# A change to a kernel

A Trainium2 kernel in raw Bass. Each change is traced through the code before it is run; then its result is given, and at the end why.

## The inputs

From the reference program:

~~~python
D_MODEL = 1024
BATCH = 1
SEQ = 512
DEPTH = 2
DEC_BATCH = 8
DEC_SEQ = 16
PAST_LEN = 128
CHUNK = 64
N_A = DEPTH // 2
N_B = DEPTH - N_A
GLA_HEADS = 4
GLA_DK = D_MODEL // 2 // GLA_HEADS
GLA_DV = D_MODEL // GLA_HEADS
GLA_RANK = 16
GLA_TAU = 16.0
GLA_BLOCK = 16
QK_W = GLA_HEADS * GLA_DK
V_W = GLA_HEADS * GLA_DV
GLA_IN = 2 * QK_W + 2 * V_W + GLA_RANK
ATT_HEADS = 16
ATT_KV_HEADS = 2
ATT_GROUP = ATT_HEADS // ATT_KV_HEADS
HEAD_DIM = D_MODEL // ATT_HEADS
KV_W = ATT_KV_HEADS * HEAD_DIM
WINDOW = 128
D_FF = 2816
CONV_W = 3
EPS = 1e-6
kernel_name = 'yoco_gla_swa_sink_convffn_stream_step'
_drawn_inputs = setup_inputs
def setup_inputs(seed: int = 0) -> dict:
    key = jax.random.key(seed)
    ks = jax.random.split(key, 32)
    f32 = jnp.float32
    def nrm(k, shape, scale=1.0):
        return jax.random.normal(k, shape, f32) * scale
    win_rows = min(WINDOW, PAST_LEN)
    return {
        'x_prompt': nrm(ks[0], (BATCH, SEQ, D_MODEL)),
        'x_sample': nrm(ks[1], (DEC_BATCH, DEC_SEQ, D_MODEL)),
        'state_gla': nrm(ks[2], (N_A, DEC_BATCH, GLA_HEADS, GLA_DK, GLA_DV)),
        'cache_k': nrm(ks[3], (DEC_BATCH, win_rows, ATT_KV_HEADS, HEAD_DIM)),
        'cache_v': nrm(ks[4], (DEC_BATCH, win_rows, ATT_KV_HEADS, HEAD_DIM)),
        'state_ffn_conv': nrm(ks[5], (DEPTH, DEC_BATCH, CONV_W - 1, 2 * D_FF)),
        'norm_mix': 1.0 + nrm(ks[6], (DEPTH, D_MODEL), 0.05),
        'norm_ffn': 1.0 + nrm(ks[7], (DEPTH, D_MODEL), 0.05),
        'norm_kv': 1.0 + nrm(ks[8], (D_MODEL,), 0.05),
        'norm_final': 1.0 + nrm(ks[9], (D_MODEL,), 0.05),
        'gla_w_in': nrm(ks[10], (N_A, D_MODEL, GLA_IN), D_MODEL ** -0.5),
        'gla_w_g2': nrm(ks[11], (N_A, GLA_RANK, QK_W), GLA_RANK ** -0.5),
        'gla_b_g2': nrm(ks[12], (N_A, QK_W), 0.1),
        'gla_g_onorm': 1.0 + nrm(ks[13], (N_A, GLA_DV), 0.05),
        'gla_w_out': nrm(ks[14], (N_A, V_W, D_MODEL), V_W ** -0.5),
        'w_kv': nrm(ks[15], (D_MODEL, 2 * KV_W), D_MODEL ** -0.5),
        'att_w_q': nrm(ks[16], (N_B, D_MODEL, ATT_HEADS * HEAD_DIM), D_MODEL ** -0.5),
        'att_sinks': nrm(ks[17], (N_B, ATT_HEADS), 1.0),
        'att_w_o': nrm(ks[18], (N_B, ATT_HEADS * HEAD_DIM, D_MODEL), (ATT_HEADS * HEAD_DIM) ** -0.5),
        'ffn_w_up': nrm(ks[19], (DEPTH, D_MODEL, 2 * D_FF), D_MODEL ** -0.5),
        'ffn_conv_w': nrm(ks[20], (DEPTH, CONV_W, 2 * D_FF), CONV_W ** -0.5),
        'ffn_conv_b': nrm(ks[21], (DEPTH, 2 * D_FF), 0.02),
        'ffn_w_down': nrm(ks[22], (DEPTH, D_FF, D_MODEL), D_FF ** -0.5),
    }
def setup_inputs(seed=0):
    import zlib
    import numpy as np
    out = dict(_drawn_inputs(seed))
    spreads = {}
    factors = {'att_sinks': 8.0, 'ffn_conv_b': 2.986}
    for name, (base, spread) in spreads.items():
        noise = np.random.default_rng([zlib.crc32(name.encode()), seed]).standard_normal(out[name].shape)
        drawn = base * np.exp(spread * noise) if base else spread * noise
        out[name] = __import__('jax').numpy.asarray(drawn.astype(out[name].dtype))
    for name, factor in factors.items():
        out[name] = (out[name] * factor).astype(out[name].dtype)
    return out
~~~

## The kernel

This version passes the check below. Parts that the changes do not touch are left out, as marked.

~~~python
from contextlib import ExitStack
import concourse.bass as bass
from concourse import mybir
ALU = mybir.AluOpType
ACT = mybir.ActivationFunctionType
AX = mybir.AxisListType
F32 = mybir.dt.float32
F32R = mybir.dt.float32r
BF16 = mybir.dt.bfloat16
D = 1024
SEQ = 512
NS, SL = 8, 16
T = SEQ + NS * SL
KT = D // 128
TT = T // 128
HALF = T // 2
H, DK, DV, RANK = 4, 128, 256, 16
# ... lines 18 to 26 left out
def build(nc, A, O):
    ctx = ExitStack()
    with ctx:
# ... lines 30 to 45 left out
        def sem(name):
            return ctx.enter_context(nc.semaphore(name))
        x_area, xs_area = area(4 * KT * T), area(8 * KT * T)
        X = at("x_res", [128, KT, T], F32, x_area)
# ... lines 50 to 60 left out
        ident = sb("ident", [128, 128])
        ones = sb("ones", [128, 128])
        RB = sb("rstd_cols", [128, T])
        RT = sb("rstd_rows", [128, TT])
        ss_area = area(4 * T)
        SS = at("sum_sq", [128, T], F32, ss_area)
# ... lines 67 to 101 left out
        LA = at("log_gate", [128, H, T], F32, x_area)
        M16 = at("carry16", [128, T], BF16, x_area + 4 * H * T)
        M128 = at("carry128", [128, T], BF16, x_area + 4 * H * T + 2 * T)
        B16 = at("cum16", [128, T], F32, x_area + 4 * H * T + 4 * T)
        B128 = at("cum128", [128, T], F32, x_area + 4 * H * T + 8 * T)
# ... lines 107 to 134 left out
        TLC = fb("tail_cols", [128, NIT, 4, 18])
# ... lines 136 to 151 left out
        VC = at("cache_v", [128, NS, KVH, HD], F32, DRAW_AREA)
        VS = at("v_shifted", [128, TT - 1, KVH, HD], F32, k_area)
        NFB = at("norm_final_rows", [128, D], F32, xs_area + 4 * KT * T)
        FSQ = at("final_squares", [128, D], F32, e_area + 12 * KT * T - 8 * T)
        YO = at("y_rows", [128, TT, D], F32, xs_area)
        PS = ctx.enter_context(nc.psum_tensor("ps", [128, 8, 512], F32))
        XSP = nc.dram_tensor("x_spill", [128, KT, T], F32, kind="Internal").ap()
# ... lines 159 to 164 stand in the diff
        full = sem("full")
        free = sem("free")
        x_free = sem("x_free")
        hi_done = sem("hi_done")
        lo_done = sem("lo_done")
        dhi = sem("dhi")
        dlo = sem("dlo")
        xh_done = sem("xh_done")
        xl_done = sem("xl_done")
        sq_done = sem("sq_done")
        ss_done = sem("ss_done")
        rt_sq = sem("rt_sq")
        rstd = sem("rstd")
# ... lines 178 to 181 left out
        cum = sem("cum")
# ... lines 183 to 185 left out
        s_mn = sem("s_mn")
        s_la = sem("s_la")
# ... lines 188 to 253 left out
        T_GL, T_KQ, T_VR, T_WO = 0, 2, 10, 26
# ... lines 255 to 264 left out
        U_C, U_X, U_RS, U_GL, U_KQ, U_Z = 0, 1, 9, 10, 12, 20
        X_SLOTS, RS_SLOT, GL_SLOT = (2, 3, 0), 2, 1
# ... lines 267 to 277 left out
        STATS_READ = [0, U_GL + 2, U_F[0] + 3, U_Q + 1]
# ... lines 279 to 291 left out
        def unit(u, n=HALF):
# ... lines 293 to 297 left out
        def round_tile(act, n0, i=0, inc=1):
# ... lines 299 to 301 left out
            act.activation(WH[:, n0 % 4, :, :], WRAW[:, p0 % 2, :, half:half + 128],
                           ACT.Copy).then_inc(hi_done, inc)
        def rest_tile(v, n0, i=0, inc=1):
            p0 = n0 // 2
            half = (n0 % 2) * 128
            v.wait_ge(hi_done, n0 + 1 + 4 * i)
            v.tensor_tensor(WL[:, n0 % 4, :, :], WRAW[:, p0 % 2, :, half:half + 128],
                            f32(WH[:, n0 % 4, :, :]), ALU.subtract).then_inc(lo_done, inc)
        def fm_tile(pe, n0, u0, i=0, wstep=4, ustep=4, fresh=None, release=False):
            pe.wait_ge(lo_done, n0 + 1 + wstep * i)
            if u0 >= 4:
                pe.wait_ge(free, u0 - 3 + ustep * i)
            for k in range(KT):
                if fresh is not None:
                    pe.wait_ge(xl_done, fresh + k + 1)
                for a, (w, x) in enumerate(((WH, XH), (WH, XL), (WL, XH))):
                    for f in range(2):
                        mm = pe.matmul(PS[:, 2 * (u0 % 4) + f, 0:HALF], w[:, n0 % 4, k, :],
                                       x[:, k, f * HALF:(f + 1) * HALF],
                                       start=(k == 0 and a == 0), stop=(k == KT - 1 and a == 2))
                if release and k < KT - 1:
                    mm.then_inc(x_free, 1)
            mm.then_inc(full, 1)
        def fm_half(pe, n0, u0, f, ks=range(KT)):
            for k in ks:
                for a, (w, x) in enumerate(((WH, XH), (WH, XL), (WL, XH))):
                    mm = pe.matmul(PS[:, 2 * (u0 % 4) + f, 0:HALF], w[:, n0 % 4, k, :],
                                   x[:, k, f * HALF:(f + 1) * HALF],
                                   start=(k == 0 and a == 0), stop=(k == KT - 1 and a == 2))
            return mm
        def tm_unit(pe, n0, u0, groups, i=0, fresh=None, release=False):
            pe.wait_ge(lo_done, n0 + 2 + 4 * i)
            pe.wait_ge(free, u0 - 3 + 8 * i)
            for f, t in enumerate(groups):
                for k in range(KT):
                    if fresh is not None:
                        pe.wait_ge(xl_done, fresh + k + 1)
# ... lines 339 to 345 left out
        def stat_cols(pe, u, norm):
            pe.wait_ge(ss_done, (KT + 1) * norm)
            pe.wait_ge(free, u - 3)
            for f in range(2):
                mm = pe.matmul(PS[:, 2 * (u % 4) + f, 0:HALF], ones[:, :], SS[:, f * HALF:(f + 1) * HALF],
# ... lines 351 to 358 left out
        def root_cols(act, u):
            act.wait_ge(full, u + 1)
            act.activation(halves(RB[:, :]), unit(u), ACT.Sqrt, bias=eps[:, 0:1], scale=1.0 / D).then_inc(rt_sq, 1)
# ... lines 362 to 369 left out
        def invert(v, count):
            v.wait_ge(rt_sq, count + 1)
            v.reciprocal(RB[:, :], RB[:, :]).then_inc(rstd, 1)
        def round_x(act, k, vec):
            act.activation(XH[:, k, :], X[:, k, :], ACT.Copy, scale=NW[:, vec + k:vec + k + 1]).then_inc(xh_done, 1)
        def rest_x(v, k, vec, base):
            v.wait_ge(xh_done, base + k + 1)
            v.scalar_tensor_tensor(out=XL[:, k, :], in0=X[:, k, :], scalar=NW[:, vec + k:vec + k + 1],
                                   in1=f32(XH[:, k, :]), op0=ALU.mult, op1=ALU.subtract).then_inc(xl_done, 1)
        def square_x(act, k, norm, k2=None, i=0):
# ... lines 380 to 382 left out
            x = X[:, k, :] if k2 is None else X[:, bass.ds(k2, 1), :].rearrange("p a t -> p (a t)")
            act.activation(SQ[:, k % 2, :], x, ACT.Square).then_inc(sq_done, 1)
        def add_and_resplit(v, n0, u0, vec, base):
            for j in range(KT - 1):
                add_x(v, j, u0 + j)
                rest_tile(v, n0 + 4 + j)
# ... lines 389 to 392 left out
            rest_tile(v, n0 + 4 + KT - 1)
# ... lines 394 to 406 left out
        def clear_sums(pool, norm):
            pool.wait_ge(full, STATS_READ[norm])
            pool.memset(SS[:, :], 0.0).then_inc(ss_done, 1)
        def add_squares(pool, k, norm, i=0):
# ... lines 411 to 413 left out
            pool.tensor_tensor(SS[:, :], SS[:, :], SQ[:, k % 2, :], ALU.add).then_inc(ss_done, 1)
        def add_x(v, m, u0, i=0, ustep=12, inc=1):
            v.wait_ge(full, u0 + 1 + ustep * i)
            v.tensor_tensor(halves(X[:, m, :]), halves(X[:, m, :]), unit(u0), ALU.add).then_inc(free, inc)
# ... lines 418 to 424 left out
        def ffn_pe(pe, L):
            t0, u0 = T_F[L], U_F[L]
            def up(js, us, base, i0, i, first):
                for j, u in zip(js, us):
                    fm_tile(pe, t0 + 4 * i0 + j, u0 + base + u, i, 4, 12, fresh=XLF[L] if first and j == 0 else None)
                    if first and j == 0:
                        stat_cols(pe, u0 + 2, NORM_F[L])
            def down(base, us, i0, i):
                for m, u in enumerate(us):
# ... lines 434 to 438 left out
                    for k in range(2):
                        for a, (wt, y) in enumerate(((DH, YH), (DH, YL), (DL, YH))):
                            for f in range(2):
                                mm = pe.matmul(PS[:, 2 * (w % 4) + f, 0:HALF], wt[:, k, 128 * m:128 * m + 128],
                                               y[:, k, f * HALF:(f + 1) * HALF],
                                               start=(k == 0 and a == 0), stop=(k == 1 and a == 2))
                    mm.then_inc(full, 1)
            def last_down(base):
                n = NIT * (L + 1)
                for ms, k in ((range(4), 0), (range(4), 1), (range(4, 8), None)):
                    for m in ms:
# ... lines 450 to 454 left out
                        for kk in ([k] if k is not None else [0, 1]):
                            for a, (wt, y) in enumerate(((DH, YHF), (DH, YLF), (DL, YHF))):
                                for f in range(2):
                                    mm = pe.matmul(PS[:, 2 * (w % 4) + f, 0:HALF], wt[:, kk, 128 * m:128 * m + 128],
                                                   y[kk][:, f * HALF:(f + 1) * HALF],
# ... lines 460 to 475 left out
            for n in range(NIT):
                b = 2 * (u0 % 4) + n // 8
                pe.transpose(PS[:, b, 64 * (n % 8):64 * (n % 8) + 64], STR[:, n, :], ident[0:64, 0:64])
            for c in range(4):
                o = 64 * (NIT - 8) + 2 * FT * c
                mm = pe.transpose(PS[:, b, o:o + 2 * FT], CRAW[:, c, :], ident[0:2 * FT, 0:2 * FT])
            mm.then_inc(full, 1)
            step(0, 0, True)
            with pe.Fori(0, NIT - 2) as i:
# ... lines 485 to 488 left out
            for q, ns in enumerate(TAILS):
                u = u0 + FFN_UNITS - 2 + q
                pe.wait_ge(free, u - 3)
                for j, n in enumerate(ns):
                    mm = pe.transpose(PS[0:72, 2 * (u % 4) + j // 4, 128 * (j % 4):128 * (j % 4) + 128],
                                      TLC[:, n, :, :].rearrange("p a b -> p (a b)"), ident[:, :])
                mm.then_inc(full, 1)
        def ffn_dve(v, L, last, nextvec, nextx):
            t0, u0 = T_F[L], U_F[L]
            def evac(j, u, i, i0, first):
                w = u0 + u
                if first and j == 0:
                    invert(v, RC[NORM_F[L]])
                    v.wait_ge(rstd, RC[NORM_F[L]] + 1)
# ... lines 503 to 512 left out
                nb = SEQ - HALF
                v.tensor_tensor(UB[:, j, 2:2 + HALF], PS[:, b, 0:HALF], RB[:, 0:HALF], ALU.mult)
                v.tensor_tensor(UB[:, j, 2 + HALF:2 + SEQ], PS[:, b + 1, 0:nb], RB[:, HALF:SEQ], ALU.mult)
                v.tensor_tensor(UB[:, j, SEQ + 2:CW].rearrange("p (s c) -> p s c", s=NS)[:, :, 2:2 + SL],
                                PS[:, b + 1, nb:HALF].rearrange("p (s c) -> p s c", s=NS),
                                RB[:, SEQ:T].rearrange("p (s c) -> p s c", s=NS), ALU.mult).then_inc(free, inc)
            def tile_col(j, i0, i):
                return (FT if j >= 2 else 0) + j % 2 + 2 * i0 + 2 * i
            def conv_taps(j, i0, i):
# ... lines 522 to 524 left out
                v.scalar_tensor_tensor(out=CB[:, j, :], in0=UB[:, j, 1:1 + CC], scalar=CWT[:, 1, bass.ds(c, 1)],
                                       in1=CB[:, j, :], op0=ALU.mult, op1=ALU.add).then_inc(conv, 1)
                v.wait_ge(conv, 2 * n + 1 + 8 * i)
                v.scalar_tensor_tensor(out=CB[:, j, :], in0=UB[:, j, 2:2 + CC], scalar=CWT[:, 2, bass.ds(c, 1)],
                                       in1=CB[:, j, :], op0=ALU.mult, op1=ALU.add).then_inc(conv, 1)
            def gate(j, i0, i):
# ... lines 531 to 533 left out
                v.tensor_tensor(Y[:, j, 0:SEQ], CB[:, j, 0:SEQ], CB[:, 2 + j, 0:SEQ], ALU.mult)
                a = CB[:, j, SEQ:CC].rearrange("p (s c) -> p s c", s=NS)[:, :, 2:2 + SL]
                b = CB[:, 2 + j, SEQ:CC].rearrange("p (s c) -> p s c", s=NS)[:, :, 2:2 + SL]
                v.tensor_tensor(Y[:, j, SEQ:T].rearrange("p (s c) -> p s c", s=NS), a, b, ALU.mult).then_inc(y_done, 1)
# ... lines 538 to 547 left out
            def gate_tiles(i0, i, first, ahead):
                b = fu(i0)
                for j, u in zip((0, 1), fpos(first)[0]):
                    evac(j, b + u, i, i0, first)
                    if ahead:
                        rest_tile(v, t0 + 4 * i0 + j + 4, i)
# ... lines 554 to 615 left out
        def ffn_act(act, L, last, nextvec, nextnorm):
# ... lines 617 to 625 left out
            def round_y(j, i0, i):
                act.wait_ge(y_done, 2 * (NIT * L + i0) + j + 1 + 2 * i)
                hi = YHF[j][:, :] if i0 == NIT - 1 else YH[:, j, :]
                act.activation(hi, Y[:, j, :], ACT.Copy).then_inc(yh, 1)
            def round_down(c, i0, i):
                act.activation(DH[:, :, 256 * c:256 * c + 256], DRAW[:, :, 256 * c:256 * c + 256],
                               ACT.Copy).then_inc(dhi, 1)
# ... lines 633 to 679 left out
        def ffn_pool(pool, L):
            u0 = U_F[L]
            def gather(jj, w, i0, i):
                pool.wait_ge(free, w + 1 + 12 * i)
                a = slice(2 * jj, 2 * jj + 2)
                to = TLC[:, bass.ds(i0 + i, 1), a, :].rearrange("p o a c -> p (o a) c")
# ... lines 686 to 715 left out
        def ffn_sp(sp, L):
            t0 = T_F[L]
            def step(i0, i):
                for q in range(2):
                    p0 = t0 // 2 + 2 * i0 + q
                    sp.wait_ge(lo_done, 2 * p0 - 2 + 4 * i)
# ... lines 722 to 732 left out
        def later_piece(sp, p):
            w, c = later[p]
            sp.wait_ge(lo_done, 2 * p - 2)
# ... lines 736 to 781 left out
        def att_pe(pe):
# ... lines 783 to 796 left out
            for j in range(1, 4):
                fm_tile(pe, T_AQ + j, u_q(j))
            for g in range(KVH):
                u = U_KT + g
                pe.wait_ge(free, u - 3)
                for t in range(TT):
                    mm = pe.transpose(PS[:, 2 * (u % 4) + t // 4, 128 * (t % 4):128 * (t % 4) + 128],
                                      KD[:, t, g, :, :].rearrange("p a d -> p (a d)"), ident[:, :])
                mm.then_inc(full, 1)
            pe.wait_ge(s_cache, 16 * 4)
            for g in range(KVH):
                u = U_KC + g
                pe.wait_ge(free, u - 3)
                for s in range(NS):
                    mm = pe.transpose(PS[:, 2 * (u % 4) + s // 4, 128 * (s % 4):128 * (s % 4) + 128],
                                      KCR[:, s, g, :, :].rearrange("p a d -> p (a d)"), ident[:, :])
# ... lines 813 to 841 left out
            def transposes(n):
# ... lines 843 to 849 left out
                if n >= NPR:
                    for j in range(4):
                        for x, k in enumerate((WIN, SL)):
                            mm = pe.transpose(PS[0:k, prob_bank(x), 128 * j:128 * j + 128],
                                              probs(n, WIN * x + (WIN + SL) * j, k), ident[:, :])
                else:
                    w = keys_of(n)
                    w0, w1 = key_parts(n)
                    for j in range(4 if w0 else 0):
                        mm = pe.transpose(PS[:, prob_bank(0), 128 * j:128 * j + 128],
                                          probs(n, w * j + (CH * (j % 2) if w1 else 0), 128), ident[:, :])
                    for y in range(2 if w1 else 0):
                        mm = pe.transpose(PS[:, prob_bank(1), 128 * y:128 * y + 128],
                                          probs(n, 2 * w * y + (128 if w0 else 0), 128), ident[:, :])
# ... lines 864 to 902 left out
            for j in range(4, 8):
                fm_tile(pe, T_AQ + j, u_q(j))
                if j == 6:
                    scores(0)
            for n in range(1, NATT + 3):
                if n < NATT:
                    scores(n)
                if n == NATT + 1:
                    pe.wait_ge(lo_done, T_AO + 1)
                    pe.wait_ge(a_ex, NATT - 1)
                    pe.wait_ge(a_ol, 2 * HALF // CH)
                    fm_half(pe, T_AO, U_AO, 0)
# ... lines 915 to 918 left out
            pe.wait_ge(lo_done, T_AO + 2)
            pe.wait_ge(a_ex, NATT)
            fm_half(pe, T_AO + 1, U_AO + 1, 0)
            pe.wait_ge(a_ol, NATT)
            for j in range(2):
                fm_half(pe, T_AO + j, U_AO + j, 1).then_inc(full, 1)
            for j in range(2, KT):
                fm_tile(pe, T_AO + j, U_AO + j, release=j == KT - 1)
# ... lines 927 to 960 left out
        def att_dve(v):
            v.wait_ge(rt_sq, RC[2] + 1)
            v.reciprocal(RT[:, :], RT[:, :]).then_inc(rstd, 1)
            v.wait_ge(rstd, RC[2] + 1)
            for j, groups in enumerate(TMU):
                u = U_KV + j
                v.wait_ge(full, u + 1)
                if j == 1:
                    v.wait_ge(rt_sq, RC[2] + 2)
                    for k in range(KT):
                        rest_x(v, k, V_MIX + KT, XF[0] + 2 * KT)
                for f, t in enumerate(groups):
                    k = PS[:, 2 * (u % 4) + f, 0:KVH * HD].rearrange("p (g d) -> p g d", g=KVH)
                    vv = PS[:, 2 * (u % 4) + f, KVH * HD:256].rearrange("p (g d) -> p g d", g=KVH)
                    for dup in range(2):
                        v.tensor_scalar(KD[:, t, :, dup, :], k, RT[:, t:t + 1], None, ALU.mult)
                    o = V4[:, :, :] if t == TT - 1 else VP[:, t, :, :]
                    mm = v.tensor_scalar(o, vv, RT[:, t:t + 1], None, ALU.mult)
                mm.then_inc(free, 2 if j == 2 else 1)
            for n in (T_AQ + 2, T_AQ + 3):
                rest_tile(v, n)
# ... lines 982 to 984 left out
            for half in range(2):
                rows = slice(CH * half, CH * half + CH)
                v.tensor_scalar(SKP[rows, :].rearrange("p (m e) -> p m e", e=2),
                                SKB[rows, :].rearrange("p (m f e) -> p m f e", f=2, e=2)[:, :, half, :], -1.0, None, ALU.mult)
            v.tensor_tensor(SKT[:, :], SKB[:, :], HB[:, :], ALU.mult).then_inc(sink_v, 1)
            v.wait_ge(sink_v, 1)
            v.tensor_reduce(SKR[:, :], SKT[:, :].rearrange("p (g h) -> p g h", g=KVH), AX.X, ALU.add,
                            negate=True).then_inc(sink_v, 1)
            def maxima(n):
# ... lines 994 to 1005 left out
                v.tensor_reduce(m, sc, AX.X, ALU.max, negate=True).then_inc(a_chain, 1)
# ... lines 1007 to 1010 left out
            def normalise(n):
                b = n % 2
                v.wait_ge(a_ex, n + 1)
                v.tensor_tensor(ES[:, b, :], ES[:, b, :], SE[:, b, :], ALU.add).then_inc(a_sum, 1)
                v.wait_ge(a_sum, 2 * n + 1)
                v.reciprocal(ES[:, b, :], ES[:, b, :]).then_inc(a_sum, 1)
# ... lines 1017 to 1019 left out
                v.tensor_tensor(p, p, ES[:, b, :].rearrange("p (j k) -> p j k", k=1).to_broadcast([128, 4, w]), ALU.mult)                    .then_inc(a_p, 1)
# ... lines 1021 to 1032 left out
            v.reciprocal(RB[:, :], RB[:, :]).then_inc(rstd, 1)
            v.wait_ge(rstd, RC[2] + 2)
            for j in range(KT):
# ... lines 1036 to 1051 left out
                v.scalar_tensor_tensor(out=QF[:, j // 2, :, j % 2, :].rearrange("p (a c) q -> p a c q", a=2),
                                       in0=unit(u_q(j)).rearrange("p a (c q) -> p a c q", q=CH),
                                       scalar=HD ** -0.5, in1=RB[:, :].rearrange("p (a c q) -> p a c q", a=2, q=CH),
                                       op0=ALU.mult, op1=ALU.mult).then_inc(free, 1)
                if j < KT - 1:
                    rest_tile(v, T_AQ + 4 + j)
            v.wait_ge(free, U_AO)
            for n in range(1, NATT + 4):
                if n < NATT:
                    maxima(n)
                if n == 3:
                    rest_tile(v, T_AQ + 4 + KT - 1)
# ... lines 1064 to 1070 left out
        def att_act(act):
            load_table(act, ACT.Sqrt)
            act.wait_ge(s_stat, 1)
            act.activation(RT[:, :], PS[:, STAT_ROWS, 0:TT], ACT.Sqrt, bias=eps[:, 0:1], scale=1.0 / D).then_inc(rt_sq, 1)
            act.wait_ge(s_stat, 2)
            for f in range(2):
                mm = act.activation(RB[:, f * HALF:(f + 1) * HALF], PS[:, STAT_COLS + f, 0:HALF], ACT.Sqrt,
                                    bias=eps[:, 0:1], scale=1.0 / D)
            mm.then_inc(rt_sq, 1)
# ... lines 1080 to 1102 left out
            def to_sbuf(n):
# ... lines 1104 to 1107 left out
                if key_parts(n)[0]:
                    act.activation(PTA[:, b, :], PS[:, prob_bank(0), :], ACT.Copy).then_inc(a_pt, 1)
                else:
                    act.activation(PTB[:, b, 0:256], PS[:, prob_bank(1), 0:256], ACT.Copy).then_inc(a_pt, 1)
            def round_out(n):
                act.wait_ge(a_o, n + 1)
                i_, oh, _ = heads_out(n)
                act.activation(oh, i_, ACT.Copy).then_inc(a_oh, 1)
# ... lines 1116 to 1126 left out
        def final_pe(pe):
            for t in range(TT):
                u = U_Y + t
                pe.wait_ge(free, u - 3)
                for k in range(KT):
                    if t == 0:
                        pe.wait_ge(free, U_Y - 2 - KT + k + 1)
                    mm = pe.transpose(PS[:, 2 * (u % 4) + k // 4, 128 * (k % 4):128 * (k % 4) + 128],
                                      X[:, k, 128 * t:128 * t + 128], ident[:, :])
                mm.then_inc(full, 1)
        def final_act(act):
            load_table(act, ACT.Sqrt)
            for t in range(TT):
# ... lines 1140 to 1145 left out
                act.activation(RT[:, t:t + 1], SSF[:, t:t + 1], ACT.Sqrt, bias=eps[:, 0:1], scale=1.0 / D).then_inc(rt_sq, 1)
        def rows_unit(u):
            return PS[:, 2 * (u % 4):2 * (u % 4) + 2, :].rearrange("p b c -> p (b c)")
        def final_dve(v):
            v.wait_ge(s_nfb, 16)
            for t in range(TT):
                u = U_Y + t
                v.wait_ge(rt_sq, RC[4] + t + 1)
                v.reciprocal(RT[:, t:t + 1], RT[:, t:t + 1]).then_inc(rstd, 1)
                v.wait_ge(rstd, RC[4] + t + 1)
                v.scalar_tensor_tensor(out=YO[:, t, :], in0=rows_unit(u), scalar=RT[:, t:t + 1], in1=NFB[:, :],
                                       op0=ALU.mult, op1=ALU.mult).then_inc(free, 1)
# ... lines 1158 to 1179 left out
        def front_sp(sp):
# ... lines 1181 to 1184 left out
                for t in range(TT):
                    sp.dma_start(XIN[:, t, c], xp[:, t, c] if t < TT - 1 else xs[:, c]).then_inc(s_xin[f][t], 16)
                if f == 0:
                    w, o = pieces[0]
                    sp.dma_start(WRAW[:, 0, :, 0:RANK], w.rearrange("(k p) n -> p k n", p=128)[:, :, o:o + RANK])\
                        .then_inc(s_raw[0], 16)
            w, o = pieces[1]
# ... lines 1192 to 1197 stand in the diff
                sp.wait_ge(lo_done, 2 * p - 2)
                sp.dma_start(WRAW[:, p % 2, :, :], w.rearrange("(k p) n -> p k n", p=128)[:, :, c:c + 256])\
                    .then_inc(s_raw[p % 2], 16)
            def state_in(h):
                if h:
                    sp.wait_ge(s_sout, 16 * h)
                sp.dma_start(S0[:, :, :], A["state_gla"][0, :, h].rearrange("s p d -> p s d")).then_inc(s_s0, 16)
# ... lines 1205 to 1217 left out
            sp.wait_ge(full, U_Z + 4)
# ... lines 1219 to 1231 left out
            sp.dma_start(X[:, :, :], XSP).then_inc(s_xback, 16)
# ... lines 1233 to 1237 left out
        def front_pool(pool):
            pool.memset(ident[:, :], 0.0).then_inc(s_setup, 1)
            pool.memset(ones[:, :], 1.0).then_inc(s_setup, 1)
# ... lines 1241 to 1244 left out
            pool.affine_select(out=ident[:, :], in_=ident[:, :], compare_op=ALU.not_equal, fill=1.0, base=0,
# ... lines 1246 to 1275 left out
                                   pattern=[[-sup, ns], [0, w]], channel_multiplier=1).then_inc(s_mask, 1)
                n += 1
            pool.wait_ge(s_mask, n)
            pool.affine_select(out=m0, in_=m0, compare_op=ALU.is_ge, fill=0.0, base=0,
                               pattern=[[BLK, 128 // BLK], [1, BLK]], channel_multiplier=-1).then_inc(s_mask, 1)
            for l, (v, ns, w) in list(enumerate(views))[1:]:
                pool.affine_select(out=v, in_=v, compare_op=ALU.is_ge, fill=0.0, base=w - 1,
# ... lines 1283 to 1296 stand in the diff
            for k in range(KT):
                add_squares(pool, k, 1)
        NMASK = 1 + 4 + 4 + 4
        def kq_view(i, j):
            return QK[:, bass.ds(4 * i + j, 1), :].rearrange("p a t -> p (a t)")
        def front_pe(pe):
            pe.wait_ge(s_setup, 7)
            pe.wait_ge(s_const, 16 * 6)
            pe.transpose(PS[:, 0, 0:NVEC], NRAW[:, :], ident[0:NVEC, 0:NVEC]).then_inc(full, 1)
            def to_columns(k):
                for t in range(TT):
                    if k % 4 == 0:
                        pe.wait_ge(s_xin[k // 4][t], 16)
                    if t == 0 and k >= 2:
                        pe.wait_ge(free, U_X + k - 2 if k >= 3 else U_C + 1)
                    mm = pe.transpose(PS[:, 2 * X_SLOTS[k % 3] + t // 4, 128 * (t % 4):128 * (t % 4) + 128],
                                      XIN[:, t, 128 * k:128 * k + 128], ident[:, :])
                mm.then_inc(full, 1)
            def low_rank(k):
                pe.wait_ge(xl_done, k + 1)
                for a, (w, x) in enumerate(((WH, XH), (WH, XL), (WL, XH))):
                    for f in range(2):
                        mm = pe.matmul(PS[0:RANK, 2 * GL_SLOT + f, 0:HALF], w[:, T_GL % 4, k, 0:RANK],
                                       x[:, k, f * HALF:(f + 1) * HALF],
                                       start=(k == 0 and a == 0), stop=(k == KT - 1 and a == 2))
                return mm
            for k in range(3):
                to_columns(k)
            pe.wait_ge(lo_done, T_GL + 2)
# ... lines 1326 to 1343 stand in the diff
                pe.wait_ge(free, u - 3)
                for f in range(2):
# ... lines 1346 to 1354 stand in the diff
                turn_gated(pe, g, 0)
            pe.wait_ge(ot_low, 1)
            turn_gated(pe, TT - 1, 0)
            pe.wait_ge(att, STEPS)
            pe.wait_ge(kt_done, STEPS)
            pe.wait_ge(lo_done, T_WO + 1)
            pe.wait_ge(ot_low, 3)
            fm_half(pe, T_WO, U_WO, 0, range(4))
            pe.wait_ge(ot_low, TT)
            fm_half(pe, T_WO, U_WO, 1, range(4))
# ... lines 1365 to 1371 left out
            pe.wait_ge(lo_done, T_WO + 2)
            fm_half(pe, T_WO + 1, U_WO + 1, 0, range(4))
# ... lines 1374 to 1376 left out
            fm_half(pe, T_WO + 1, U_WO + 1, 1, range(4))
            pe.wait_ge(free, U_OT + 3)
            fm_half(pe, T_WO, U_WO, 0, range(4, KT))
            pe.wait_ge(free, U_OT + TT)
            fm_half(pe, T_WO, U_WO, 1, range(4, KT)).then_inc(full, 1)
            for f in range(2):
                mm = fm_half(pe, T_WO + 1, U_WO + 1, f, range(4, KT))
            mm.then_inc(full, 1)
            for j in range(2, 4):
                fm_tile(pe, T_WO + j, U_WO + j)
            for j in range(4, 8):
                fm_tile(pe, T_WO + j, U_WO + j, release=j == KT - 1)
        def front_dve(v):
            v.wait_ge(s_setup, 7)
            v.wait_ge(full, 1)
            v.tensor_copy(NW[:, :], PS[:, 0, 0:NVEC]).then_inc(free, 1)
            v.wait_ge(free, 1)
            for k in range(KT):
                x = x_columns(k)
# ... lines 1396 to 1402 stand in the diff
                                    ALU.subtract).then_inc(lo_done, 2)
                if k == 3:
                    v.tensor_reduce(EO[:, 0:1], EV[:, :], AX.X, ALU.add).then_inc(dve, 1)
                    v.wait_ge(dve, 1)
                    v.tensor_scalar(EO[:, 1:2], EO[:, 0:1], -1.0, 1.0, ALU.mult, ALU.add).then_inc(dve, 1)
# ... lines 1408 to 1421 stand in the diff
            v.tensor_tensor(halves(GLS[0:RANK, :]), PS[0:RANK, 2 * GL_SLOT:2 * GL_SLOT + 2, 0:HALF],
                            halves(RB[0:RANK, :]), ALU.mult).then_inc(free, 3)
            for n in (4, 5):
                rest_tile(v, n)
            with v.Fori(0, 2) as i:
                for j in range(4):
                    v.wait_ge(full, U_KQ + j + 1 + 4 * i)
                    v.tensor_tensor(halves(kq_view(i, j)), unit(U_KQ + j), halves(RB[:, :]), ALU.mult)\
                        .then_inc(free, 1)
                    rest_tile(v, T_KQ + 4 + j, i)
            v.wait_ge(s_spill, 16)
            v.memset(M16[:, :], 1.0).then_inc(dve, 1)
            v.memset(M128[:, :], 1.0).then_inc(dve, 1)
            v.wait_ge(dve, 4)
            v.memset(M16[:, 0:T:BLK], 0.0).then_inc(dve, 1)
            v.memset(M128[:, 0:SEQ:128], 0.0).then_inc(dve, 1)
            v.memset(M128[:, SEQ:T:SL], 0.0).then_inc(dve, 1)
            for h in range(H):
                v.wait_ge(full, U_Z + h + 1)
# ... lines 1441 to 1455 stand in the diff
            for n in range(2):
                rest_tile(v, T_VR + 4 + n)
            vr_evict(v, TT + 1)
            gla_operands(v, 0)
            vr_evict(v, TT + 2)
            gla_level_operands(v, 0)
            gla_queries(v, 0)
            for m in range(TT + 3, 2 * TT):
                vr_evict(v, m)
# ... lines 1465 to 1474 left out
            for n in range(2):
                rest_tile(v, T_WO + 2 + n)
# ... lines 1477 to 1482 left out
        def head_inverse(v, h):
            c = slice(TT * h, TT * h + TT)
            v.wait_ge(rt_h, 2 * h + 1)
            v.reciprocal(RH[:, c], RH[:, c]).then_inc(rt_h, 1)
        def scale_head(e, h, g):
            r_, n = RS[:, g, DV * h:DV * h + DV], RH[:, TT * h + g:TT * h + g + 1]
            if h == H - 1:
                return e.tensor_scalar(r_, r_, n, None, ALU.mult)
            return e.activation(r_, r_, ACT.Copy, scale=n)
        OT_B = ((0, 1, 7, 4, 0), (1, 6, 7, 0, 1))
        def turn_gated(pe, g, p):
            for kt in range(4 * p, 4 * p + 4):
                mm = pe.transpose(PS[:, OT_B[p][g], 128 * (kt % 4):128 * (kt % 4) + 128],
                                  RS[:, g, 128 * kt:128 * kt + 128], ident[:, :])
            mm.then_inc(full if p else ot_part, 1)
        def gated_hi(act, g, p):
# ... lines 1499 to 1502 left out
            for e in range(2):
                i_, oh, _ = ot_views(g, p, e)
                mm = act.activation(oh, i_, ACT.Copy, scale=NW[:, V_ON + e:V_ON + e + 1])
            mm.then_inc(oth, 1)
        def gated_lo(v, g, p):
            v.wait_ge(oth, TT * p + g + 1)
            for e in range(2):
                i_, oh, ol = ot_views(g, p, e)
                mm = v.scalar_tensor_tensor(out=ol, in0=i_, scalar=NW[:, V_ON + e:V_ON + e + 1], in1=f32(oh),
                                            op0=ALU.mult, op1=ALU.subtract)
# ... lines 1513 to 1518 left out
        def x_columns(k):
            b = 2 * X_SLOTS[k % 3]
            return PS[:, b:b + 2, :].rearrange("p b c -> p (b c)")[:, 0:T]
        def front_act(act):
# ... lines 1523 to 1535 left out
            for k in range(KT):
                act.wait_ge(full, U_X + k + 1)
                act.activation(XH[:, k, :], x_columns(k), ACT.Copy, scale=NW[:, V_MIX + k:V_MIX + k + 1])\
                    .then_inc(xh_done, 1)
                if k == 0:
                    act.wait_ge(s_raw[0], 16)
                    act.activation(WH[:, T_GL % 4, :, 0:RANK], WRAW[:, 0, :, 0:RANK], ACT.Copy).then_inc(hi_done, 2)
                elif k <= 4:
                    for n in {1: (0,), 2: (1,), 3: (2, 3), 4: (4,)}[k]:
# ... lines 1545 to 1557 stand in the diff
                for j in range(4):
                    act.wait_ge(full, U_KQ + j + 1 + 4 * i)
                    round_tile(act, T_KQ + 4 + j, i)
            for h in range(H):
                act.wait_ge(full, U_Z + h + 1)
                act.activation(halves(AB[:, h, :]), unit(U_Z + h), ACT.Abs, bias=NW[:, V_BG + h:V_BG + h + 1])\
                    .then_inc(s_mn, 1)
            act.wait_ge(s_mn, H)
            act.activation(AB[:, :, :], AB[:, :, :], ACT.Exp, scale=-1.0).then_inc(s_mn, 1)
            act.wait_ge(s_mn, H + 1)
            act.activation(AB[:, :, :], AB[:, :, :], ACT.Ln, bias=1.0).then_inc(s_mn, 1)
# ... lines 1569 to 1589 left out
        def vr_group(pe, m):
            n0 = T_VR + 2 * (m // TT)
            t = GO[m % TT]
            pe.wait_ge(lo_done, n0 + 2)
# ... lines 1594 to 1602 left out
        def vr_evict(e, m):
            h, is_v, t = group(m)
            e.wait_ge(vr_full, m + 1)
            i_, r = PS[:, VR_B[m % 2], 0:DV], RT[:, t:t + 1]
            if is_v:
                e.tensor_scalar(V[:, t, DV * (h % 2):DV * (h % 2) + DV], i_, r, None, ALU.mult).then_inc(v_free, 1)
            elif h == 0:
                e.tensor_scalar(RS[:, t, 0:DV], i_, r, None, ALU.mult).then_inc(r_free, 1)
            else:
                e.activation(RS[:, t, DV * h:DV * h + DV], i_, ACT.Copy, scale=r).then_inc(r_free, 1)
# ... lines 1613 to 1617 left out
        def gla_pe(pe):
            pe.wait_ge(s_mask, NMASK)
            def scores(n):
# ... lines 1621 to 1630 left out
                pe.transpose(PS[:, TR_B, 0:128], kr(s)[:, 128 * g:128 * g + 128], ident[:, :]).then_inc(tr_full, 1)
# ... lines 1632 to 1693 left out
                        turn_gated(pe, g, 0)
                outputs(n)
        def span(ap, l, odd):
            hf = BLK << (l - 1)
            return ap.rearrange("p (s two r) -> p s two r", two=2, r=hf)[:, :, odd, :]
        def gla_sums(v, h):
            if h:
# ... lines 1701 to 1708 stand in the diff
            if h >= 2:
                v.wait_ge(sc_full, TT * (h - 1))
            for l in range(1, 4):
                hf = BLK << (l - 1)
                even, odd = span(B128[:, 0:SEQ], l, 0), span(B128[:, 0:SEQ], l, 1)
                mm = v.tensor_tensor(span(lev(s, l), l, 1), odd,
                                     even[:, :, hf - 1:hf].to_broadcast([128, SEQ // (2 * hf), hf]), ALU.subtract)
            mm.then_inc(argl, 1)
        def gla_operands(v, h):
            s = h % 2
            v.wait_ge(exps, h + 1)
            v.tensor_tensor(kd(s), kd(s), QK[:, h, :], ALU.mult)
            v.tensor_tensor(qd(s), qd(s), QK[:, H + h, :], ALU.mult).then_inc(prep, 1)
# ... lines 1722 to 1730 left out
        def gla_level_operands(v, h):
            s = h % 2
            v.wait_ge(expl, h + 1)
            for l in range(1, 4):
                mm = v.tensor_tensor(span(lev(s, l), l, 1), span(lev(s, l), l, 1), span(QK[:, H + h, 0:SEQ], l, 1), ALU.mult)
            mm.then_inc(prepl, 1)
        def pool_kr(pool, h):
            s = h % 2
            pool.wait_ge(cum, 2 * h + 2)
            if h >= 2:
                pool.wait_ge(tr_full, TT * (h - 1))
            b = B128[:, 0:SEQ].rearrange("p (g t) -> p g t", t=128)
            pool.tensor_tensor(kr(s)[:, 0:SEQ].rearrange("p (g t) -> p g t", t=128),
                               b[:, :, 127:128].to_broadcast([128, TT - 1, 128]), b, ALU.subtract)
            bs = B16[:, SEQ:T].rearrange("p (s t) -> p s t", t=SL)
            pool.tensor_tensor(kr(s)[:, SEQ:T].rearrange("p (s t) -> p s t", t=SL),
                               bs[:, :, SL - 1:SL].to_broadcast([128, NS, SL]), bs, ALU.subtract).then_inc(argk, 1)
        def pool_operands(pool, h):
            s = h % 2
            pool.wait_ge(exps, h + 1)
            pool.tensor_tensor(kr(s), kr(s), QK[:, h, :], ALU.mult)
            pool.tensor_tensor(QI[:, s, :], QI[:, s, :], QK[:, H + h, 0:SEQ], ALU.mult).then_inc(prepp, 1)
        def pool_levels(pool, h):
# ... lines 1754 to 1756 left out
            for l in range(1, 4):
                hf = BLK << (l - 1)
                even = span(B128[:, 0:SEQ], l, 0)
# ... lines 1760 to 1762 left out
        def pool_level_operands(pool, h):
            s = h % 2
            pool.wait_ge(expl, h + 1)
            for l in range(1, 4):
                mm = pool.tensor_tensor(span(lev(s, l), l, 0), span(lev(s, l), l, 0), span(QK[:, h, 0:SEQ], l, 0), ALU.mult)
            mm.then_inc(preplp, 1)
        def gla_exps(act, h):
            s = h % 2
            c = 1.0 / GATE
            act.wait_ge(cum, 2 * h + 2)
# ... lines 1773 to 1780 left out
            act.activation(kd(s), B16[:, :], ACT.Exp, scale=-c)
            act.activation(qd(s), B16[:, :], ACT.Exp, scale=c)
            act.activation(QI[:, s, :], B128[:, 0:SEQ], ACT.Exp, scale=c)
            act.activation(DEC[:, s, 0:4], B128[:, 127:SEQ:128], ACT.Exp, scale=c)
            act.activation(DEC[:, s, 4:12], B16[:, SEQ + SL - 1:T:SL], ACT.Exp, scale=c)
# ... lines 1786 to 1797 left out
        def gla_dve(v):
            def mask(n):
# ... lines 1800 to 1803 left out
                if g == TT - 1:
                    v.tensor_tensor(AT[:, n % 2, :], PS[:, SC_B, 0:128], MASK[:, 0, :], ALU.mult).then_inc(att, 1)
# ... lines 1806 to 1808 left out
                v.tensor_tensor(MPR[:, :], PS[:, SC_B, :], MASK[:, :, :].rearrange("p l q -> p (l q)"), ALU.mult)\
                    .then_inc(prod, 1)
                v.wait_ge(prod, 4 * (n // TT) + n % TT)
                v.tensor_reduce(AT[:, n % 2, :], MPR[:, :].rearrange("p (l q) -> p q l", l=4), AX.X, ALU.add)\
                    .then_inc(att, 1)
            def after(n):
# ... lines 1815 to 1820 left out
                v.tensor_tensor(r, PS[:, O_B, 0:DV], r, ALU.mult).then_inc(og, 1)
                for x in range(4 if j == 0 else 1):
# ... lines 1823 to 1825 left out
                    if j == 0:
                        for e in range(2):
                            q = 2 * x + e
                            mm = v.scalar_tensor_tensor(out=S0[:, q, :], in0=S0[:, q, :],
                                                        scalar=DEC[:, h % 2, 4 + q:5 + q],
                                                        in1=PS[:, b, DV * e:DV * e + DV], op0=ALU.mult, op1=ALU.add)
# ... lines 1832 to 1836 left out
                    else:
                        v.wait_ge(st_done, cnt)
                        v.scalar_tensor_tensor(out=ST[:, :], in0=ST[:, :], scalar=DEC[:, h % 2, j - 1:j],
                                               in1=PS[:, b, 0:DV], op0=ALU.mult, op1=ALU.add).then_inc(st_done, 1)
            def between(n):
                h, j = n // TT, n % TT
                if n in REST_AT:
                    for x in range(2):
                        rest_tile(v, T_VR + 2 * REST_AT[n] + x)
                if h + 1 < H:
                    if j == 0:
                        gla_sums(v, h + 1)
# ... lines 1849 to 1857 left out
            for n in range(STEPS):
                mask(n)
                between(n)
                for m in fill(n):
                    if group(m)[1]:
                        vr_evict(v, m)
# ... lines 1864 to 1867 left out
        def gla_act(act):
            def keys(n):
# ... lines 1870 to 1872 left out
                if GO[n % TT] == TT - 1:
                    act.activation(KTK[:, 2 * (n % 2), :], PS[:, TR_B, 0:128], ACT.Copy, scale=EO[:, 0:1])
                    act.activation(KTK[:, 2 * (n % 2) + 1, :], PS[:, TR_B, 0:128], ACT.Copy,
                                   scale=EO[:, 1:2]).then_inc(kt_done, 1)
                else:
                    act.activation(KTK[:, 2 * (n % 2), :], PS[:, TR_B, 0:128], ACT.Copy).then_inc(kt_done, 1)
# ... lines 1879 to 1901 left out
            for n in range(STEPS):
# ... lines 1903 to 1908 left out
                for m in fill(n):
                    if not group(m)[1]:
                        vr_evict(act, m)
# ... lines 1912 to 1927 left out
        def _(pool):
# ... lines 1929 to 1935 left out
            with pool.Fori(0, 2) as i:
# ... lines 1937 to 1981 left out
~~~

## The check

Each version is built for the chip and then run in the instruction-level simulator with its race detector on. The run must end, and the outputs must be finite and agree with the reference within bounds. A version can fail by a data race, a semaphore race, a deadlock, NaN or inf, wrong values, a read of memory that it has not written, or a refusal by the build. The simulator fills memory that was never written with NaN and refuses most reads of bytes that still belong to an earlier tile. The race detector takes semaphore waits and drains, with what follows from them, as order. Queue order serves between TensorE's matmuls and transposes, except in the row-tile case below; on another engine it does not order a compute instruction's write after an earlier compute instruction's read, whatever the distance. It also counts as data races, when nothing orders them, two engines on one PSUM bank and 32-partition quadrant, reads included; two matmuls from different row tiles of one tiling mode into one bank and quadrant; and two Pool instructions in which different Q7 cores both read or both write the same 16 partitions, the cores being counted from each operand's start partition. A wait on an engine's compute instruction covers its earlier compute instructions. Most reads of SBUF or PSUM bytes last written under another tensor's name are refused, padding included.

## Change 1, to the kernel above

~~~diff
--- before.py
+++ after.py
@@ -159,6 +159,7 @@
         s_const = sem("s_const")
         s_xin = [[sem(f"s_xin{t}_half{f}") for t in range(TT)] for f in range(2)]
         xsq_done = sem("xsq_done")
+        x_copied = sem("x_copied")
         s_raw = [sem("s_raw0"), sem("s_raw1")]
         s_draw = sem("s_draw")
         s_setup = sem("s_setup")
@@ -1192,6 +1193,7 @@
             sp.dma_start(WRAW[:, 1, :, :], w.rearrange("(k p) n -> p k n", p=128)[:, :, o:o + 256]).then_inc(s_raw[1], 16)
             sp.dma_start(G2[0:RANK, :], A["gla_w_g2"][0]).then_inc(s_g2, 16)
             sp.wait_ge(free, U_X + KT)
+            sp.wait_ge(x_copied, 3)
             sp.dma_start(XSP, X[:, :, :]).then_inc(s_spill, 16)
             def piece(p):
                 w, c = pieces[p]
@@ -1283,14 +1285,10 @@
                                    pattern=[[2 * w, ns], [0, w]], channel_multiplier=-1).then_inc(s_mask, 1)
             pool.wait_ge(full, U_Z + 4)
             pool.memset(QM[:, :, :, :], 0.0).then_inc(zset, 1)
-            pool_kr(pool, 0)
-            pool_operands(pool, 0)
             for h in range(H):
-                if h:
-                    pool_kr(pool, h)
+                pool_kr(pool, h)
                 pool_levels(pool, h)
-                if h:
-                    pool_operands(pool, h)
+                pool_operands(pool, h)
                 pool_level_operands(pool, h)
             pool.wait_ge(sc_full, STEPS)
             clear_sums(pool, 1)
@@ -1326,18 +1324,23 @@
             for k in range(KT):
                 if k + 3 < KT:
                     to_columns(k + 3)
-                if k == KT - 1:
-                    pe.wait_ge(free, U_X + 7)
-                    pe.wait_ge(rstd, 2)
-                    for f in range(2):
-                        mm = pe.matmul(PS[:, 2 * RS_SLOT + f, 0:HALF], ones[:, :], SS[:, f * HALF:(f + 1) * HALF],
-                                       start=True, stop=True)
-                    mm.then_inc(full, 1)
                 mm = low_rank(k)
             mm.then_inc(full, 2)
-            with pe.Fori(0, 2) as i:
-                for j in range(4):
-                    fm_tile(pe, T_KQ + j, U_KQ + j, i)
+            pe.wait_ge(lo_done, T_KQ + 1)
+            pe.wait_ge(x_copied, 1)
+            for f in range(2):
+                fm_half(pe, T_KQ, U_KQ, f, range(4))
+            pe.wait_ge(x_copied, 2)
+            pe.wait_ge(rstd, 2)
+            for f in range(2):
+                mm = pe.matmul(PS[:, 2 * RS_SLOT + f, 0:HALF], ones[:, :], SS[:, f * HALF:(f + 1) * HALF],
+                               start=True, stop=True)
+            mm.then_inc(full, 1)
+            for f in range(2):
+                mm = fm_half(pe, T_KQ, U_KQ, f, range(4, KT))
+            mm.then_inc(full, 1)
+            for j in range(1, 2 * H):
+                fm_tile(pe, T_KQ + j, U_KQ + j)
             pe.wait_ge(s_g2, 16)
             for h in range(H):
                 u = U_Z + h
@@ -1346,9 +1349,10 @@
                     mm = pe.matmul(PS[:, 2 * (u % 4) + f, 0:HALF], G2[0:RANK, DK * h:DK * h + DK],
                                    GLS[0:RANK, f * HALF:(f + 1) * HALF], start=True, stop=True)
                 mm.then_inc(full, 1)
-            pe.wait_ge(free, U_Z + 4)
+            pe.wait_ge(free, U_Z + 1)
             for m in range(2 * TT):
                 vr_group(pe, m)
+            pe.wait_ge(free, U_Z + 4)
             gla_pe(pe)
             pe.wait_ge(st_done, 8 * H - 1)
             for g in (2, 3):
@@ -1396,7 +1400,8 @@
                 v.wait_ge(xh_done, k + 1)
                 v.scalar_tensor_tensor(out=XL[:, k, :], in0=x, scalar=NW[:, V_MIX + k:V_MIX + k + 1],
                                        in1=f32(XH[:, k, :]), op0=ALU.mult, op1=ALU.subtract).then_inc(xl_done, 1)
-                v.tensor_copy(X[:, k, :], x).then_inc(free, 1)
+                if k < 5:
+                    v.tensor_copy(X[:, k, :], x).then_inc(free, 1 if k < 4 else 4)
                 if k == 0:
                     v.wait_ge(hi_done, T_GL + 2)
                     v.tensor_tensor(WL[:, T_GL % 4, :, 0:RANK], WRAW[:, 0, :, 0:RANK], f32(WH[:, T_GL % 4, :, 0:RANK]),
@@ -1408,14 +1413,13 @@
                 if k == 4:
                     v.wait_ge(xsq_done, 2 * TT)
                     v.tensor_tensor(RT[:, :], SSH[:, 0:TT], SSH[:, TT:2 * TT], ALU.add).then_inc(xsq_done, 1)
-                    rest_tile(v, 2)
-                if k == 5:
-                    v.wait_ge(rt_sq, 1)
-                    v.reciprocal(RT[:, :], RT[:, :]).then_inc(rstd, 1)
-                    v.wait_ge(rstd, 1)
-                    for t in range(TT):
-                        mm = v.tensor_scalar(SS[:, 128 * t:128 * t + 128], ident[:, :], RT[:, t:t + 1], None, ALU.mult)
-                    mm.then_inc(rstd, 1)
+            rest_tile(v, 2)
+            v.wait_ge(rt_sq, 1)
+            v.reciprocal(RT[:, :], RT[:, :]).then_inc(rstd, 1)
+            v.wait_ge(rstd, 1)
+            for t in range(TT):
+                mm = v.tensor_scalar(SS[:, 128 * t:128 * t + 128], ident[:, :], RT[:, t:t + 1], None, ALU.mult)
+            mm.then_inc(rstd, 1)
             rest_tile(v, 3)
             v.wait_ge(full, U_GL + 2)
             v.wait_ge(rt_sq, 2)
@@ -1441,15 +1445,16 @@
                 v.wait_ge(s_mn, h + 1)
                 v.tensor_scalar(halves(LA[:, h, :]), unit(U_Z + h), NW[:, V_BG + h:V_BG + h + 1], 0.0,
                                 ALU.add, ALU.min).then_inc(free, 1)
-            v.wait_ge(s_mn, H + 2)
-            for m in range(3):
-                vr_evict(v, m)
+            vr_evict(v, 0)
+            vr_evict(v, 1)
             v.wait_ge(s_mn, H + 2)
             v.tensor_tensor(LA[:, :, :], LA[:, :, :], AB[:, :, :], ALU.subtract).then_inc(s_la, 1)
-            vr_evict(v, 3)
+            vr_evict(v, 2)
             v.wait_ge(s_la, 1)
             v.wait_ge(dve, 7)
-            gla_sums(v, 0)
+            gla_sum(v, 0, B16, M16)
+            vr_evict(v, 3)
+            gla_sum(v, 0, B128, M128)
             vr_evict(v, 4)
             gla_levels(v, 0)
             vr_evict(v, TT)
@@ -1545,13 +1550,15 @@
                         squares(TT + n)
                 if k == 4:
                     round_tile(act, 2)
-                if k == 5:
+                if k == KT - 1:
                     act.wait_ge(xsq_done, 2 * TT + 1)
                     act.activation(RT[:, :], RT[:, :], ACT.Sqrt, bias=eps[:, 0:1], scale=1.0 / D).then_inc(rt_sq, 1)
             round_tile(act, 3)
-            act.wait_ge(full, U_RS + 1)
+            for k in range(5, KT):
+                act.wait_ge(xl_done, k + 1)
+                act.activation(X[:, k, :], x_columns(k), ACT.Copy).then_inc(x_copied, 1)
+            act.wait_ge(full, U_GL + 2)
             act.activation(halves(RB[:, :]), PS[:, 2 * RS_SLOT:2 * RS_SLOT + 2, 0:HALF], ACT.Copy).then_inc(rt_sq, 1)
-            act.wait_ge(full, U_GL + 2)
             for n in (4, 5):
                 round_tile(act, n)
             with act.Fori(0, 2) as i:
@@ -1701,8 +1708,10 @@
                 v.wait_ge(exps, h)
                 v.wait_ge(argk, h)
                 v.wait_ge(argp, h)
-            v.tensor_tensor_scan(B16[:, :], M16[:, :], LA[:, h, :], 0.0, ALU.mult, ALU.add).then_inc(cum, 1)
-            v.tensor_tensor_scan(B128[:, :], M128[:, :], LA[:, h, :], 0.0, ALU.mult, ALU.add).then_inc(cum, 1)
+            gla_sum(v, h, B16, M16)
+            gla_sum(v, h, B128, M128)
+        def gla_sum(v, h, to, carry):
+            v.tensor_tensor_scan(to[:, :], carry[:, :], LA[:, h, :], 0.0, ALU.mult, ALU.add).then_inc(cum, 1)
         def gla_levels(v, h):
             s = h % 2
             v.wait_ge(cum, 2 * h + 2)
~~~

### Trace

1. The hunks, in order.
 a. New semaphore `x_copied`.
 b. SP waits for `x_copied` 3 as well before the spill of `X` to `XSP`.
 c. Pool, head 0: `pool_levels` now comes before `pool_operands`.
 d. PE front: the row-statistic matmul leaves the low-rank loop and sits inside the first KQ tile, which is split into `fm_half` pieces. The `Fori` over KQ tiles is unrolled. `free` and `x_copied` waits change.
 e. PE waits `free` U_Z+1 before `vr_group`, and U_Z+4 only before `gla_pe`.
 f. DVE copies `X` only for k below 5, the last copy adding 4 to `free`.
 g. `rest_tile(v, 2)` and the `RT`/`SS` work move behind the loop.
 h. DVE eviction and scan order for head 0 changes.
 i. ACT takes the square root at k=7, copies `X` 5..7, and waits `full` 12 before `RB`.
 j. `gla_sum` is split out of `gla_sums`.

2. `free`. The `NW` copy gives 1, k=0..3 give 2..5, and k=4 adds 4 to reach 9. k=5..7 add nothing. The old total was 1+8=9. `GLS` adds 3 to reach 12 = U_KQ, the KQ tiles give 13..20, and Z gives 21..24. `to_columns(k)` for k>=3 waits k-1. k=3 needs 2 (copy 0, slot 2), k=5 needs 4 (copy 2, slot 0), k=6 needs 5 (copy 3, slot 2), and k=7 needs 6, met only at 9 after copy 4 (slot 3). Each overwritten slot has been copied. The ACT read of it came before `xh_done`, which DVE awaited. The count holds.

3. `full`. `NRAW` gives 1 and the columns give 2..9. Low rank adds 2 for 11, the statistic 12, and the first KQ tile 13 = U_KQ+1. Before, the statistic gave 10 and low rank 12. Does a waiter still mean the old 10? The ACT wait `U_RS + 1` (10) is gone, and ACT now uses `U_GL + 2` = 12, which is the statistic itself. DVE waits 12 and `rt_sq` 2. `STATS_READ[1]` = 12 covers the matmul that reads `SS`, so the later `clear_sums(pool, 1)` stays ordered.

4. PSUM banks in the front. Columns 5, 6 and 7 sit in slots 0, 2 and 3: banks 0-1, 4-5 and 6-7. Low rank has banks 2-3.
 The first KQ unit is 12, banks 0-1. It waits `x_copied` 1, ACT's copy of column 5, itself behind `xl_done` 6. So all three readers of column 5 are finished.
 The statistic goes to banks 4-5 after `x_copied` 2, column 6, by the same chain.
 Unit 13 (banks 2-3) waits `free` 10, met only by `GLS`, the reader of those banks.
 Unit 14 (banks 4-5) waits 11, also met by `GLS`. DVE waited `rt_sq` 2 before it, so ACT's read of the statistic is over.
 Unit 15 (banks 6-7) waits 12. Is the copy of column 7 over? ACT issues it before the `RB` activation, and a wait on that activation covers it. DVE passed that wait before `GLS`. Closed.
 Unit 16 waits 13, the eviction of unit 12.

5. Does splitting the first KQ tile damage the accumulation? `fm_half` starts at k=0, a=0 and stops at k=7, a=2, each half in its own bank. The statistic between them uses `start=True` in banks 4 and 5. The Trainium skill's PSUM page gives the clear as the whole 2 KiB bank of the output over the quadrants written, so banks 0 and 1 keep their bits. The low-rank groups finished before. `range(4)` and `range(4, KT)` together cover all k. The single increment follows the last half, and matmuls complete in order.

6. Operands of the first KQ tile. `lo_done` 3 gives tile 2, and `low_rank(7)` waited `xl_done` 8 on the same queue. Unrolled tiles j=1..7 wait `lo_done` 4..10 and `free` 10..16, the old values for i=0 and i=1. ACT rounds tile 4 over `WH` slot 0, last read by low rank, after `full` 12. Tile 6 takes slot 2 after `full` 13, when every half of tile 2 is complete. Closed.

7. Can the front block itself? ACT at k=7 waits `xsq_done` 11, added by DVE at k=4. DVE's loop to k=7 needs only `xh_done`, `hi_done` and squares issued at earlier k. ACT then rounds tile 3 and waits `xl_done` 6..8, and none of these needs the moved DVE block. DVE runs `rest_tile(v, 2)` (`hi_done` 3 from ACT k=4), waits `rt_sq` 1, writes `SS` and raises `rstd` to 2. PE needs `lo_done` 3, `x_copied` 2 and `rstd` 2, all reachable. `full` 12 then frees ACT and DVE. SP issues piece 1 and `G2` before its new wait, and piece 2 serves tiles 4 and 5, which ACT reads only after `x_copied` 3. The inner waits of `round_tile` are left out, but tiles 2 and 3 are the first full users of their slots. No cycle is visible.

8. `X` and the spill. DVE writes slices 0..4, ending at `free` 9, and ACT writes 5..7, ending at `x_copied` 3. SP waits for both, so the DMA reads finished bytes. Is the ACT copy legal and equal? It is an fp32 PSUM read into fp32 SBUF with no scale. `M16`, `M128` and `LA` reuse `x_area` only after `s_spill` 16.

9. `RT` and `SS`: DVE adds, ACT takes the root after `xsq_done` 11, DVE inverts after `rt_sq` 1, and the `SS` writes follow `rstd` 1. PE reads after `rstd` 2. Only the position changed.

10. Early value groups. Z units 20..23 hold banks 0-1, 2-3, 4-5 and 6-7. PE passes at `free` 21, when only unit 20 is evicted. DVE waited `s_mn` 1 first, so ACT's `Abs` read of it is over. This is safe if `VR_B` lies in banks 0 and 1. The definition of `VR_B` is left out, and so is the inside of `vr_group`. `OT_B` starts with 0 and 1 for transposes inside the GLA loop, which is consistent with that but no proof. `gla_pe`, which needs other banks, waits 24. This place stays open on unseen lines. Weights: `lo_done` 12 and 14 are reached in the KQ loop, since `rest_tile` goes up to tile 13.

11. DVE tail. `vr_evict` 0 and 1 now precede the `s_mn` wait. Could `RS` cover bytes ACT reads then? ACT works on `AB`, which the later `LA` subtraction still reads, and the old code also evicted 0..2 before that subtraction, so `RS` does not cover it. Groups are evicted in order 0, 1, 2, 3, 4, and PE needs nothing from the scans. `B16` is scanned after `s_la` 1 and `dve` 7, so `LA` and the masks are complete. `cum` reaches 1 then 2; the printed waits use 2h+2. For h>=1, `gla_sums` does the same two scans after its waits.

12. Pool head 0. `pool_kr` waits `cum` 2 and raises `argk`, then `pool_levels` writes even spans while DVE writes odd spans. `pool_operands` waits `exps` 1. Could `exps` hang on it? ACT's exponentials need `cum` and Pool's `argk`, which comes earlier. The opening waits of `pool_levels` are left out, but heads 1 to 3 already ran in this order, and `argp` only arrives sooner. `kr` itself is still multiplied after ACT's exponential.

13. Weighing. Counts of `free`, `full`, `lo_done` and `rstd` close, and so do the spill and the reuse of column slots. The riskiest new access is PE writing value groups after `free` 21. It is closed by `pe.wait_ge(free, U_Z + 1)` for banks 0 and 1, with the bank constant unseen. The next riskiest is unit 15 over column 7, closed by DVE's `rt_sq` 2 wait before `GLS`. No printed line shows a fault, so the forecast is a pass. The residual risk is a bank race at the value groups.

Verdict before the run: it passes the check (chance of passing: 86 in 100).

### Result

The version failed with a data race.

~~~text
RaceCondition: Single-core race (core 0)
READ(log_gate_94) without proper synchronization with prior op WRITE(log_gate_94) which is DVE instruction #52, but this READ is only synchronized with DVE instructions through #51.
Prior Instruction I-2165 : DVE TensorScalarPtr wait:S[s_mn]>=2 out=[dt.float32@log_gate_94_set+640:[[2560, 128], [1, 640]]] in=[dt.float32@ps_set+1024:[[4096, 128], [512, 2], [1, 320]], dt.float32@vectors_63_set+51:[[54, 128], [1, 1]], 0] op0=AluOpType.add reverse0=False op1=AluOpType.min reverse1=False apply_transpose=False is_tensor_scalar_addr=False is_scalar_tensor_tensor=False is_tensor_tensor_scan=False negate_second_output=False  update:S[free]++1
Current Instruction I-2177 : DVE TensorTensor wait:S[s_mn]>=6 out=[dt.float32@log_gate_94_set:[[2560, 128], [1, 2560]]] in=[dt.float32@log_gate_94_set:[[2560, 128], [1, 2560]], dt.float32@gate_tail_86_set:[[2560, 128], [1, 2560]]] op=AluOpType.subtract  update:S[s_la]++1
~~~

## Trying a fix

The message names two DVE instructions. I-2165, DVE #52, writes `LA` at element 640, head 1, after `s_mn` 2, and adds to `free`. I-2177 is the subtraction over all 2560 elements of `LA`, waiting only for `s_mn` 6; it is ordered behind DVE #51, the head 0 write. `s_mn` is raised by ACT and orders none of these DVE writes. The old order came round through PE: `free` 24, a value group, then `vr_full` in `vr_evict`, with 24 the fourth head's eviction. Change 1 lowered PE's wait to `free` U_Z+1, 21, so the evictions now prove only head 0. The writes of heads 1 to 3, `free` 22 to 24, are uncovered. A repair must order all four before the subtraction. A DVE wait for `free` U_Z+4 there does so and leaves PE's earlier start alone. The scans have their own `s_la` wait.

~~~diff
--- before.py
+++ after.py
@@ -1449,4 +1449,5 @@
             vr_evict(v, 1)
             v.wait_ge(s_mn, H + 2)
+            v.wait_ge(free, U_Z + 4)
             v.tensor_tensor(LA[:, :, :], LA[:, :, :], AB[:, :, :], ALU.subtract).then_inc(s_la, 1)
             vr_evict(v, 2)
~~~

The `free` count reaches 24 with head 3's write, and that increment also covers heads 0 to 2, so the subtraction is ordered behind all four. All increments it needs are already issued earlier on DVE, so no deadlock arises and no count changes. The value groups record theirs on `v_free` and `r_free`. What remains is a fault hidden behind this one, chiefly the unseen `VR_B` banks or a lost order inside the GLA start; a pass is likelier. Chance of passing: 86 in 100.

The patched version passed the check.

The pass confirms that the subtraction lacked an order behind the `LA` writes of heads 1 to 3. The patch cures this: `v.wait_ge(free, U_Z + 4)` covers all four `LA` writes that the subtraction reads. It keeps PE's start at `free` 21 and both evictions ahead of the subtraction, so no part of the change is given up. No other printed place needs mending. The patched version was not run on a chip.

## Why change 1 failed

Queue order on DVE does not order a read after an earlier write; a semaphore wait or a drain must, directly or through a chain. Before the change, PE's wait before `vr_group` and the wait for `vr_full` in `vr_evict` formed that chain. The increment of `vr_full` is not among the printed lines; that the message finds the read ordered through DVE #51 agrees with this chain.

Chip (not run): the Trainium skill's VectorE page says the DRAIN does not make a same-engine read-after-write safe. In its measurements, however, one intervening DVE op removed the stale read. Here at least two evictions lie between the last write and the read, so harm is unclear.

The trace in hindsight. Step 11 went wrong, and step 10 prepared it. Step 10 treated `pe.wait_ge(free, U_Z + 1)` only as a question of PSUM banks and weights. It did not ask what the old value had ordered for others.

Step 11 said "so `LA` and the masks are complete" from `s_la` 1 and `dve` 7. It never asked what made the subtraction's own input complete. It used the old evictions before the subtraction to argue about `RS` and `AB`, and missed that they carried the wait.

Step 13 then ranked the bank placement of the value groups as the risk. Its sentence that no printed line shows a fault was false: the lowered wait and the subtraction are both printed. The patched version keeps that early PE start and passes, so the bank placement was not a fault that this check reports.

To carry over. When a change lowers a semaphore wait on one engine, list every later instruction on any engine that relied on that wait through a chain, including the engine that made the increments. For each same-engine read-after-write outside TensorE, name the wait or drain that still covers every writer.
